# A change to a kernel

A Trainium2 kernel in Tile for eight cores. Each change is traced through the code before it is run; then its result is given, and at the end why.

## The reference

~~~python
import jax, jax.numpy as jnp
from jax import lax
import numpy as np
D_MODEL = 2048
BATCH = 1
SEQ = 512
DEPTH = 1
CHUNK = 64
N_MIXERS = 2
EPS = 1e-6
SSM_EXPAND = 2
D_INNER = SSM_EXPAND * D_MODEL
SSM_HEADDIM = 64
SSM_HEADS = D_INNER // SSM_HEADDIM
SSM_GROUPS = 8
SSM_HEADS_PER_GROUP = SSM_HEADS // SSM_GROUPS
SSM_STATE = 128
SSM_CONV = 4
SSD_CHUNK = CHUNK
CONV_DIM = D_INNER + 2 * SSM_GROUPS * SSM_STATE
SSM_IN = D_INNER + CONV_DIM + SSM_HEADS
DT_MIN = 1e-3
DT_MAX = 1e-1
POOL_EXPAND = 2
D_POOL = POOL_EXPAND * D_MODEL
POOL_WINDOWS = (2, 4, 8, 16)
POOL_GROUPS = len(POOL_WINDOWS)
POOL_GROUP_DIM = D_POOL // POOL_GROUPS
kernel_name = "hybrid_ssd_multiscale_pool_trunk"
def rmsnorm(x, g):
    xf = x.astype(jnp.float32)
    y = xf * lax.rsqrt(jnp.mean(xf * xf, axis=-1, keepdims=True) + EPS)
    return (y * g.astype(jnp.float32)).astype(x.dtype)
def causal_depthwise_conv(x, w, b):
    k_taps = w.shape[0]
    length = x.shape[1]
    xp = jnp.pad(x, ((0, 0), (k_taps - 1, 0), (0, 0)))
    y = b
    for k in range(k_taps):
        y = y + xp[:, k:k + length] * w[k]
    return y
def ssd_chunked_scan(xdt, a_dt, bm, cm):
    bsz, length, g, r, p = xdt.shape
    n = bm.shape[-1]
    n_chunks = length // SSD_CHUNK
    def to_chunks(t):
        t = t.reshape((bsz, n_chunks, SSD_CHUNK) + t.shape[2:])
        return jnp.moveaxis(t, 1, 0)
    mask = jnp.tril(jnp.ones((SSD_CHUNK, SSD_CHUNK), dtype=bool))[None, :, :, None, None]
    def step(state, inp):
        xc, ac, bc, cc = inp
        cs = jnp.cumsum(ac, axis=1)
        seg = cs[:, :, None] - cs[:, None, :]
        decay = jnp.exp(jnp.where(mask, seg, -jnp.inf))
        cb = jnp.einsum("blgn,bsgn->blsg", cc, bc)
        y_diag = jnp.einsum("blsg,blsgr,bsgrp->blgrp", cb, decay, xc)
        y_off = jnp.einsum("blgn,bgrpn,blgr->blgrp", cc, state, jnp.exp(cs))
        last = cs[:, -1]
        w_in = jnp.exp(last[:, None] - cs)
        new_state = state * jnp.exp(last)[..., None, None] + jnp.einsum(
            "bsgn,bsgr,bsgrp->bgrpn", bc, w_in, xc)
        return new_state, y_diag + y_off
    state0 = jnp.zeros((bsz, g, r, p, n), jnp.float32)
    _, ys = lax.scan(step, state0, (to_chunks(xdt), to_chunks(a_dt), to_chunks(bm), to_chunks(cm)))
    return jnp.moveaxis(ys, 0, 1).reshape(bsz, length, g, r, p)
def ssm_mixer(h, w_in, conv_w, conv_b, dt_bias, a_log, d_skip, norm_g, w_out):
    bsz, length, _ = h.shape
    g, r, p, n = SSM_GROUPS, SSM_HEADS_PER_GROUP, SSM_HEADDIM, SSM_STATE
    proj = h @ w_in
    z = proj[..., :D_INNER]
    xbc = proj[..., D_INNER:D_INNER + CONV_DIM]
    dt = proj[..., D_INNER + CONV_DIM:]
    xbc = jax.nn.silu(causal_depthwise_conv(xbc, conv_w, conv_b)).astype(jnp.float32)
    xs = xbc[..., :D_INNER].reshape(bsz, length, g, r, p)
    bm = xbc[..., D_INNER:D_INNER + g * n].reshape(bsz, length, g, n)
    cm = xbc[..., D_INNER + g * n:].reshape(bsz, length, g, n)
    dt = jax.nn.softplus(dt.astype(jnp.float32) + dt_bias.astype(jnp.float32))
    dt = dt.reshape(bsz, length, g, r)
    a = -jnp.exp(a_log.astype(jnp.float32)).reshape(g, r)
    y = ssd_chunked_scan(xs * dt[..., None], dt * a, bm, cm)
    y = y + d_skip.astype(jnp.float32).reshape(g, r, 1) * xs
    y = y.reshape(bsz, length, D_INNER) * jax.nn.silu(z.astype(jnp.float32))
    y = rmsnorm(y, norm_g)
    return y.astype(h.dtype) @ w_out
def pool_mixer(h, w_in, w_group, scale, w_out):
    bsz, length, _ = h.shape
    proj = h @ w_in
    u = proj[..., :D_POOL].astype(jnp.float32).reshape(bsz, length, POOL_GROUPS, POOL_GROUP_DIM)
    gate = proj[..., D_POOL:].astype(jnp.float32)
    cs = jnp.cumsum(u, axis=1)
    pos = jnp.arange(1, length + 1, dtype=jnp.int32)
    means = []
    for gi, win in enumerate(POOL_WINDOWS):
        c = cs[:, :, gi]
        shifted = jnp.pad(c, ((0, 0), (win, 0), (0, 0)))[:, :length]
        cnt = jnp.minimum(pos, win).astype(jnp.float32)[None, :, None]
        means.append((c - shifted) / cnt)
    mixed = jnp.stack(means, axis=2) - u
    mixed = jnp.einsum("blgc,gcd->blgd", mixed, w_group.astype(jnp.float32))
    mixed = mixed.reshape(bsz, length, D_POOL) * scale.astype(jnp.float32)
    y = mixed * jax.nn.silu(gate)
    return y.astype(h.dtype) @ w_out
def setup_float32(seed: int = 0) -> dict:
    key = jax.random.key(0)
    ks = jax.random.split(key, 20)
    n_a = (DEPTH + N_MIXERS - 1) // N_MIXERS
    n_b = DEPTH // N_MIXERS
    f32 = jnp.float32
    x = jax.random.normal(ks[0], (BATCH, SEQ, D_MODEL), f32)
    ln_g = 1.0 + 0.05 * jax.random.normal(ks[1], (DEPTH, D_MODEL), f32)
    final_g = 1.0 + 0.05 * jax.random.normal(ks[2], (D_MODEL,), f32)
    ssm_w_in = jax.random.normal(ks[3], (n_a, D_MODEL, SSM_IN), f32) * D_MODEL ** -0.5
    ssm_conv_w = jax.random.normal(ks[4], (n_a, SSM_CONV, CONV_DIM), f32) * SSM_CONV ** -0.5
    ssm_conv_b = 0.01 * jax.random.normal(ks[5], (n_a, CONV_DIM), f32)
    u_dt = jax.random.uniform(ks[6], (n_a, SSM_HEADS), f32)
    dt0 = jnp.exp(u_dt * (np.log(DT_MAX) - np.log(DT_MIN)) + np.log(DT_MIN))
    ssm_dt_bias = dt0 + jnp.log(-jnp.expm1(-dt0))
    ssm_a_log = jnp.log(jax.random.uniform(ks[7], (n_a, SSM_HEADS), f32, 1.0, 16.0))
    ssm_d = 1.0 + 0.1 * jax.random.normal(ks[8], (n_a, SSM_HEADS), f32)
    ssm_norm_g = 1.0 + 0.05 * jax.random.normal(ks[9], (n_a, D_INNER), f32)
    ssm_w_out = jax.random.normal(ks[10], (n_a, D_INNER, D_MODEL), f32) * D_INNER ** -0.5
    pool_w_in = jax.random.normal(ks[11], (n_b, D_MODEL, 2 * D_POOL), f32) * D_MODEL ** -0.5
    pool_w_group = jax.random.normal(ks[12], (n_b, POOL_GROUPS, POOL_GROUP_DIM, POOL_GROUP_DIM), f32) * POOL_GROUP_DIM ** -0.5
    pool_scale = 1.0 + 0.1 * jax.random.normal(ks[13], (n_b, D_POOL), f32)
    pool_w_out = jax.random.normal(ks[14], (n_b, D_POOL, D_MODEL), f32) * D_POOL ** -0.5
    return {"x": x, "ln_g": ln_g, "final_g": final_g,
            "ssm_w_in": ssm_w_in, "ssm_conv_w": ssm_conv_w, "ssm_conv_b": ssm_conv_b,
            "ssm_dt_bias": ssm_dt_bias, "ssm_a_log": ssm_a_log, "ssm_d": ssm_d,
            "ssm_norm_g": ssm_norm_g, "ssm_w_out": ssm_w_out,
            "pool_w_in": pool_w_in, "pool_w_group": pool_w_group,
            "pool_scale": pool_scale, "pool_w_out": pool_w_out}
def reference_float32(x, ln_g, final_g, ssm_w_in, ssm_conv_w, ssm_conv_b, ssm_dt_bias, ssm_a_log,
              ssm_d, ssm_norm_g, ssm_w_out, pool_w_in, pool_w_group, pool_scale, pool_w_out):
    for i in range(DEPTH):
        j = i // N_MIXERS
        hn = rmsnorm(x, ln_g[i])
        if i % N_MIXERS == 0:
            x = x + ssm_mixer(hn, ssm_w_in[j], ssm_conv_w[j], ssm_conv_b[j], ssm_dt_bias[j],
                              ssm_a_log[j], ssm_d[j], ssm_norm_g[j], ssm_w_out[j])
        else:
            x = x + pool_mixer(hn, pool_w_in[j], pool_w_group[j], pool_scale[j], pool_w_out[j])
    return rmsnorm(x, final_g)
_drawn_inputs = setup_float32
def setup_float32(seed=0):
    import zlib
    import numpy as np
    out = dict(_drawn_inputs(seed))
    spreads = {}
    factors = {'ssm_conv_b': 5.767}
    for name, (base, spread) in spreads.items():
        noise = np.random.default_rng([zlib.crc32(name.encode()), seed]).standard_normal(out[name].shape)
        drawn = base * np.exp(spread * noise) if base else spread * noise
        out[name] = __import__('jax').numpy.asarray(drawn.astype(out[name].dtype))
    for name, factor in factors.items():
        out[name] = (out[name] * factor).astype(out[name].dtype)
    return out
def setup_inputs():
    return {k: jnp.asarray(v).astype(jnp.bfloat16) for k, v in setup_float32(0).items()}
def reference(**inputs):
    out = reference_float32(**{k: v.astype(jnp.float32) for k, v in inputs.items()})
    return jax.tree.map(lambda v: v.astype(jnp.bfloat16), out)
~~~

## The kernel

This version passes the check below.

~~~python
from concourse import bass, mybir
BF = mybir.dt.bfloat16
F32 = mybir.dt.float32
ALU = mybir.AluOpType
ACTF = mybir.ActivationFunctionType
AX = mybir.AxisListType
EPS = 1e-6
D = 2048
T = 512
DI = 4096
KT = 16
W8 = ("core_a", "core_b", "hbm")
def input_shard_spec():
    return {
        "ssm_dt_bias": (None, W8),
        "ssm_a_log": (None, W8),
        "ssm_d": (None, W8),
        "ssm_norm_g": (None, W8),
        "ssm_w_out": (None, W8, None),
    }
def kernel(tc, ins, outs):
    nc = tc.nc
    out = outs[0]
    x = ins["x"]
    w_in = ins["ssm_w_in"]
    conv_w = ins["ssm_conv_w"]
    conv_b = ins["ssm_conv_b"]
    V, S, G, PE, SY = nc.vector, nc.scalar, nc.gpsimd, nc.tensor, nc.sync
    gpid = nc.gpsimd.partition_id()
    with tc.tile_pool(name="cst", bufs=1) as cst, \
         tc.tile_pool(name="wk", bufs=2) as wk, \
         tc.tile_pool(name="dram", bufs=1, space=bass.MemoryType.DRAM) as dram, \
         tc.tile_pool(name="ps", bufs=4, space=bass.MemoryType.PSUM) as ps:
        with tc.manual_schedule(engines={mybir.EngineType.PE, mybir.EngineType.Pool, mybir.EngineType.DVE, mybir.EngineType.Activation, mybir.EngineType.SP}):
            def sb(name, shape, dt=BF, tag=None):
                return cst.tile(shape, dt, name=name, tag=tag or name)
            def pA(name):
                return ps.tile([128, 512], F32, name=name, tag="A")
            def pB(name, shape=(128, 512), dt=F32):
                return ps.tile(list(shape), dt, name=name, tag="B")
            prow1 = sb("prow1", [16, 128])
            prow = sb("prow", [34, 128])
            hb = sb("hb", [128, 3, 8])
            xt = sb("xt", [128, 4, D], tag="t1")
            xv = x[0].rearrange("(a p) d -> p a d", p=128)
            wv = w_in[0].rearrange("(k p) n -> p k n", p=128)
            w_bc = sb("w_bc", [128, KT, 256])
            w_x = sb("w_x", [128, KT, 512], tag="t2")
            w_z = sb("w_z", [128, KT, 512])
            w_dt = sb("w_dt", [128, KT, 8])
            w_o = sb("w_o", [128, 4, D])
            S.dma_start(out=xt[:, :, 0:256], in_=xv[:, :, 0:256])
            SY.dma_start(out=prow1[:], in_=ins["ln_g"][0].rearrange("(k f) -> k f", f=128))
            pid = nc.sync.partition_id()
            def load_x(kg):
                SY.dma_start(out=xt[:, :, 512 * kg:512 * kg + 512], in_=xv[:, :, 512 * kg:512 * kg + 512])
            def load_wx(k0, k1):
                SY.dma_start(out=w_x[:, k0:k1, :], in_=wv[:, k0:k1, bass.ds(pid * 512 + 4096, 512)])
            load_wx(0, 2)
            SY.dma_start(out=xt[:, :, 256:512], in_=xv[:, :, 256:512])
            load_wx(2, 4)
            for kg in range(1, 4):
                load_x(kg)
                load_wx(4 * kg, 4 * kg + 4)
            for i, n in enumerate(("ssm_a_log", "ssm_dt_bias", "ssm_d")):
                SY.dma_start(out=hb[:, i, :], in_=ins[n][0:1, :].partition_broadcast(128))
            SY.dma_start(out=prow[30:34, :], in_=ins["ssm_norm_g"][0].rearrange("(k f) -> k f", f=128))
            SY.dma_start(out=w_dt[:], in_=wv[:, :, bass.ds(pid * 8 + 10240, 8)])
            for i in range(2):
                for kg in range(2):
                    ks = slice(8 * kg, 8 * kg + 8)
                    SY.dma_start(out=w_bc[:, ks, 128 * i:128 * i + 128],
                                 in_=wv[:, ks, bass.ds(pid * 128 + 8192 + 1024 * i, 128)])
            for kg in range(4):
                ks = slice(4 * kg, 4 * kg + 4)
                SY.dma_start(out=w_z[:, ks, :], in_=wv[:, ks, bass.ds(pid * 512, 512)])
            wov = ins["ssm_w_out"][0].rearrange("(k p) n -> p k n", p=128)
            for k in range(4):
                SY.dma_start(out=w_o[:, k, :], in_=wov[:, k, :])
            fg = sb("fg", [128, 256])
            xres = sb("xres", [128, 4, 256])
            for b in range(8):
                ps16, bs = slice(16 * b, 16 * b + 16), slice(256 * b, 256 * b + 256)
                SY.dma_start(out=fg[ps16, :], in_=ins["final_g"][bs].unsqueeze(0).partition_broadcast(16))
                SY.dma_start(out=xres[ps16, :, :],
                             in_=x[0].rearrange("(c q) d -> q c d", q=128)[bass.ds(pid * 16, 16), :, bs])
            ones = sb("ones", [128, 128])
            ident = sb("ident", [128, 128])
            U = sb("U", [128, 128])
            warm = sb("warm", [128, 512])
            V.memset(warm[:], 0.0)
            S.preload_act_table_set("natural_log_exp_and_others")
            G.memset(ones[:], 1.0)
            G.affine_select(out=ident[:], in_=ones[:], pattern=[[-1, 128]], compare_op=ALU.is_equal,
                            fill=0.0, base=0, channel_multiplier=1)
            for t in range(4):
                G.dma_start(out=prow[4 * t:4 * t + 4, :],
                            in_=conv_w[0, t, bass.ds(gpid * 512, 512)].rearrange("(k f) -> k f", f=128))
            G.dma_start(out=prow[16:20, :], in_=conv_w[0, :, bass.ds(gpid * 128 + 4096, 128)])
            G.dma_start(out=prow[20:24, :], in_=conv_w[0, :, bass.ds(gpid * 128 + 5120, 128)])
            G.dma_start(out=prow[24:28, :], in_=conv_b[0, bass.ds(gpid * 512, 512)].rearrange("(k f) -> k f", f=128))
            G.dma_start(out=prow[28:29, :], in_=conv_b[0:1, bass.ds(gpid * 128 + 4096, 128)])
            G.dma_start(out=prow[29:30, :], in_=conv_b[0:1, bass.ds(gpid * 128 + 5120, 128)])
            G.affine_select(out=U[:], in_=ones[:], pattern=[[1, 128]], compare_op=ALU.is_ge,
                            fill=0.0, base=0, channel_multiplier=-1)
            Ls = sb("Ls", [128, 128])
            G.affine_select(out=Ls[:], in_=ones[:], pattern=[[-1, 128]], compare_op=ALU.is_gt,
                            fill=0.0, base=0, channel_multiplier=1)
            epsc = sb("epsc", [128, 1], F32)
            G.memset(epsc[:], EPS)
            sel = sb("sel", [128, 2, 16])
            selz = sb("selz", [128, 3, 16])
            s16 = sb("s16", [128, 16], F32)
            comb = sb("comb", [128, 8, 16], F32)
            def consts():
                V.tensor_reduce(out=s16[:], in_=ident[:].rearrange("q (r p) -> q p r", p=16), axis=AX.X, op=ALU.add)
                V.memset(selz[:], 0.0)
                V.tensor_copy(sel[:, 0, :], s16[:])
                V.tensor_copy(sel[:, 1, :], s16[:])
                V.tensor_copy(selz[:, 1, :], s16[:])
                V.tensor_scalar(comb[:, 0, :], s16[:], 1.0 / D, None, ALU.mult)
                V.tensor_copy(comb[:, 1:8, :], comb[:, 0:1, :].to_broadcast([128, 7, 16]))
            wps = pB("wps")
            for _ in range(5):
                PE.matmul(wps[:], warm[:, 0:128], warm[:], start=True, stop=True)
            p1 = pB("p1", (128, 16), BF)
            PE.transpose(p1[:], prow1[:], ident[0:16, 0:16])
            lng = sb("lng", [128, 16], F32)
            V.tensor_copy(lng[:], p1[:])
            for _ in range(1):
                PE.matmul(wps[:], warm[:, 0:128], warm[:], start=True, stop=True)
            def taps(i):
                if i < 4:
                    return [cwh[:, 4 * t + i:4 * t + i + 1] for t in range(4)], cwh[:, 24 + i:25 + i]
                o = 16 + 4 * (i - 4)
                return [cwh[:, o + t:o + t + 1] for t in range(4)], cwh[:, 28 + i - 4:29 + i - 4]
            hT = sb("hT", [128, KT, T])
            accs = [pA("accx") for _ in range(4)]
            ssq = sb("ssq", [128, 4, 4], F32)
            xsq = sb("xsq", [128, 512], BF)
            xsq2 = sb("xsq2", [128, 512], BF)
            def stats(kg):
                for a in range(4):
                    xa = xt[:, a, 512 * kg:512 * kg + 512]
                    if a % 2 == 0:
                        S.activation(xsq[:], xa, ACTF.Square, accum_out=ssq[:, a, kg:kg + 1])
                    else:
                        V.scalar_tensor_tensor(xsq2[:], xa, 1.0, xa, ALU.mult, ALU.mult,
                                               accum_out=ssq[:, a, kg:kg + 1])
            pc = sb("pc", [128, 34], F32)
            cwh = sb("cwh", [128, 30], F32)
            rhl = sb("rhl", [128, 2, 4])
            rb_ps = pB("rb_ps")
            def rstd_bcast():
                for a in range(4):
                    for i in range(2):
                        PE.matmul(rb_ps[:, 128 * a:128 * a + 128], rhl[:, i, a:a + 1].to_broadcast([128, 128]), ident[:],
                                  start=(i == 0), stop=(i == 1))
            rstd = sb("rstd", [128, 4], F32)
            rstd_b = sb("rstd_b", [128, T], F32)
            rstd_h = sb("rstd_h", [128, T], F32)
            def xT(k):
                tp = pB("tp", (128, 512), BF)
                for a in range(4):
                    PE.transpose(tp[:, 128 * a:128 * a + 128], xt[:, a, 128 * k:128 * k + 128], ident[:])
                if k % 2 == 1:
                    S.activation(hT[:, k, :], tp[:], ACTF.Copy, scale=lng[:, k:k + 1])
                else:
                    V.tensor_scalar(hT[:, k, :], tp[:], lng[:, k:k + 1], None, ALU.mult)
            def xmm(k, i):
                PE.matmul(accs[i][:], w_x[:, k, 128 * i:128 * i + 128], hT[:, k, :], start=(k == 0), stop=(k == KT - 1))
            def token_rstd():
                V.tensor_reduce(out=rstd[:], in_=ssq[:], axis=AX.X, op=ALU.add)
                S.activation(rstd[:], rstd[:], ACTF.Ln, scale=1.0 / D, bias=epsc[:])
                S.activation(rstd[:], rstd[:], ACTF.Exp, scale=-0.5)
                V.tensor_copy(rhl[:, 0, :], rstd[:])
                V.tensor_tensor(rhl[:, 1, :], rstd[:], rhl[:, 0, :], ALU.subtract)
            hbf = sb("hbf", [128, 3, 8], F32)
            aneg = sb("aneg", [128, 8], F32)
            Dc = sb("Dc", [128, 4], F32)
            def params():
                pp = pB("pp", (128, 34), BF)
                PE.transpose(pp[:], prow[:], ident[0:34, 0:34])
                V.tensor_copy(pc[:], pp[:])
                V.tensor_scalar(cwh[:], pc[:, 0:30], 0.5, None, ALU.mult)
                V.tensor_copy(hbf[:], hb[:])
                S.activation(aneg[:], hbf[:, 0, :], ACTF.Exp)
                V.tensor_scalar(aneg[:], aneg[:], -1.0, None, ALU.mult)
                for h in range(2):
                    V.tensor_copy(Dc[64 * h:64 * h + 64, :], hbf[64 * h:64 * h + 64, 2, h::2])
            lead = {0: [0, 1], 1: [2, 3], 3: [4], 4: [5], 5: [6], 6: [7, 8], 7: [9], 8: [10, 11], 9: [12], 10: [13, 14], 11: [15]}
            for k in range(12):
                for t in lead.get(k, []):
                    xT(t)
                for i in range(4):
                    xmm(k, i)
                if k in (3, 5, 7, 9):
                    stats((k - 3) // 2)
                if k == 4:
                    consts()
                if k == 8:
                    params()
                if k == 10:
                    token_rstd()
            rstd_bcast()
            V.tensor_copy(rstd_b[:], rb_ps[:])
            for k in range(12, 16):
                xmm(k, 0)
            xs = [sb(f"xs{i}", [128, T]) for i in range(6)]
            xsD = sb("xsD", [128, 4, T])
            class Conv:
                def __init__(self, i):
                    self.i = i
                    self.w, self.b = taps(i)
                def xr(self, acc):
                    self.x = wk.tile([128, T + 4], BF, name="xr")
                    V.memset(self.x[:, 0:3], 0.0)
                    V.tensor_tensor(self.x[:, 3:3 + T], acc[:], rstd_b[:], ALU.mult)
                    self.t0 = wk.tile([128, T], F32, name="t0")
                    S.activation(self.t0[:], self.x[:, 0:T], ACTF.Identity, bias=self.b, scale=self.w[0])
                def s(self, t):
                    V.scalar_tensor_tensor(self.t0[:], self.x[:, t:t + T], self.w[t], self.t0[:], ALU.mult, ALU.add)
                def th(self):
                    self.h = wk.tile([128, T], F32, name="th")
                    S.activation(self.h[:], self.t0[:], ACTF.Tanh)
                def fin(self):
                    V.scalar_tensor_tensor(xs[self.i][:], self.h[:], 1.0, self.t0[:], ALU.add, ALU.mult)
                def skip(self):
                    S.activation(xsD[:, self.i, :], xs[self.i][:], ACTF.Copy, scale=Dc[:, self.i:self.i + 1])
            cx = [Conv(i) for i in range(4)]
            cB, cC = Conv(4), Conv(5)
            Bm, Cm = xs[4], xs[5]
            cx[0].xr(accs[0])
            dps = pB("dps", (128, 4, 8))
            for c in range(4):
                for k in range(KT):
                    PE.matmul(dps[:, c, :], hT[:, k, 128 * c:128 * c + 128], w_dt[:, k, :],
                              start=(k == 0), stop=(k == KT - 1))
            d1 = sb("d1", [128, 4, 8], F32)
            d2 = sb("d2", [128, 4, 8], F32)
            dtv = sb("dtv", [128, 4, 8], F32)
            abf = sb("abf", [128, 4, 8])
            cx[0].s(1)
            V.tensor_tensor(d1[:], dps[:], rstd[:].unsqueeze(2).to_broadcast([128, 4, 8]), ALU.mult)
            V.tensor_tensor(d1[:], d1[:], hbf[:, 1, :].unsqueeze(1).to_broadcast([128, 4, 8]), ALU.add)
            V.scalar_tensor_tensor(d2[:], d1[:], -1.0, d1[:], ALU.mult, ALU.min)
            S.activation(d2[:], d2[:], ACTF.Exp)
            S.activation(d2[:], d2[:], ACTF.Ln, bias=1.0)
            cx[0].s(2)
            V.scalar_tensor_tensor(dtv[:], d1[:], 0.0, d2[:], ALU.max, ALU.add)
            for k in range(12, 16):
                xmm(k, 1)
            cx[0].s(3)
            V.tensor_tensor(abf[:], dtv[:], aneg[:].unsqueeze(1).to_broadcast([128, 4, 8]), ALU.mult)
            cx[0].th()
            cx[1].xr(accs[1])
            for k in range(12, 16):
                xmm(k, 2)
            cx[2].xr(accs[2])
            cx[0].fin()
            for k in range(12, 16):
                xmm(k, 3)
            ewl = sb("ewl", [128, 2, 4, 8], F32)
            wts = sb("wts", [128, 6, 8], F32)
            cbm = sb("cbm", [128, 4, 128])
            Bt = sb("Bt", [128, 4, 128])
            Wl = [sb(f"Wl{c}", [128, 8, 128]) for c in range(2)]
            def decay_pre1():
                for c in range(2):
                    G.tensor_tensor(Wl[c][:], Ls[:].unsqueeze(1).to_broadcast([128, 8, 128]),
                                    abf[:, c, :].unsqueeze(2).to_broadcast([128, 8, 128]), ALU.mult)
            ecr = sb("ecr", [24, 128])
            ecd = dram.tile([24, 128], BF, name="ecd")
            ec = sb("ec", [128, 24 * 128])
            cst32 = sb("cst32", [24, 128], F32)
            cs3 = sb("cs3", [128, 16], F32)
            csd = dram.tile([16, 128], F32, name="csd")
            csb = sb("csb", [128, 16 * 128], F32)
            def decay_cs():
                cps = pB("cps", (128, 3, 32))
                ab32 = abf[:].rearrange("p c r -> p (c r)")
                PE.matmul(cps[:, 0, :], Ls[:], ab32, start=True, stop=True)
                PE.matmul(cps[:, 1, :], ones[:], ab32, start=True, stop=True)
                PE.matmul(cps[:, 2, :], U[:], ab32, start=True, stop=True)
                cst = pB("cst", (24, 128))
                PE.matmul(cst[:], abf[:, 1:4, :].rearrange("p c r -> p (c r)"), U[:], start=True, stop=True)
                S.activation(ewl[:].rearrange("p a c r -> p a (c r)"), cps[:, 0:2, :], ACTF.Exp)
                S.activation(ecr[:], cst[:], ACTF.Exp)
                S.copy(cst32[:], cst[:])
                S.copy(cs3[:], cps[:, 2, 16:32])
                SY.dma_start(out=ecd[:, :], in_=ecr[:])
                SY.dma_start(out=csd[:, :], in_=cst32[8:24, :])
                SY.dma_start(out=ec[:], in_=ecd[:, :].rearrange("r l -> (r l)").unsqueeze(0).partition_broadcast(128))
                SY.dma_start(out=csb[:], in_=csd[:, :].rearrange("r l -> (r l)").unsqueeze(0).partition_broadcast(128))
            def decayS(c, eng):
                for r in range(8 * c - 16, 8 * c - 8):
                    eng.tensor_scalar(csb[:, 128 * r:128 * r + 128], csb[:, 128 * r:128 * r + 128], cs3[:, r:r + 1], 0.0,
                                      ALU.subtract, ALU.min)
            def decayE(c):
                decs[c] = M[c]
                S.activation(decs[c][:].rearrange("p r l -> p (r l)"), csb[:, 1024 * (c - 2):1024 * (c - 1)], ACTF.Exp)
            def state_weights():
                V.tensor_copy(wts[:, 0, :], ewl[:, 0, 0, :])
                V.tensor_copy(wts[:, 2, :], ewl[:, 0, 1, :])
                V.tensor_copy(wts[:, 5, :], ewl[:, 0, 2, :])
                V.tensor_tensor(wts[:, 1, :], ewl[:, 0, 0, :], ewl[:, 1, 1, :], ALU.mult)
                V.tensor_tensor(wts[:, 3:5, :], wts[:, 1:3, :], ewl[:, 1, 2:3, :].to_broadcast([128, 2, 8]), ALU.mult)
            def decay_pre2():
                cbp = pB("cbp", (128, 4, 128))
                for c in range(4):
                    sl = slice(128 * c, 128 * c + 128)
                    PE.matmul(cbp[:, c, :], Bm[:, sl], Cm[:, sl], start=True, stop=True)
                btp = pB("btp", (128, 4, 128), BF)
                for c in range(4):
                    PE.transpose(btp[:, c, :], Bm[:, 128 * c:128 * c + 128], ident[:])
                S.copy(Bt[:], btp[:])
                V.tensor_tensor(cbm[:], cbp[:], U[:].unsqueeze(1).to_broadcast([128, 4, 128]), ALU.mult)
            M = [sb(f"M{c}", [128, 8, 128]) for c in range(4)]
            Ce = [None] + [sb(f"Ce{c}", [128, 8, 128]) for c in range(1, 4)]
            decs = {}
            def decayA(c, h):
                if h == 0:
                    decs[c] = sb(f"dec{c}", [128, 8, 128])
                hs = slice(4 * h, 4 * h + 4)
                sg = pB("sg", (128, 4, 128))
                for q in range(4):
                    PE.matmul(sg[:, q, :], Wl[c][:, 4 * h + q, :], U[:], start=True, stop=True)
                S.activation(decs[c][:, hs, :], sg[:], ACTF.Exp)
            def decayM(c, eng=G):
                eng.tensor_tensor(M[c][:], decs[c][:], cbm[:, c, :].unsqueeze(1).to_broadcast([128, 8, 128]), ALU.mult)
            def decayB(c, eng=V):
                eng.tensor_tensor(Ce[c][:], ec[:, 1024 * (c - 1):1024 * c].rearrange("p (r l) -> p r l", r=8),
                                Cm[:, 128 * c:128 * c + 128].unsqueeze(1).to_broadcast([128, 8, 128]), ALU.mult)
            xdt = sb("xdt", [128, 4, 4, 128])
            xdw = sb("xdw", [128, 6, 4, 128])
            def xpose(i):
                xp = pB("xp", (128, 4, 2, 64), BF)
                for c in range(4):
                    PE.transpose(xp[:, c].rearrange("p h d -> p (h d)"), xs[i][:, 128 * c:128 * c + 128], ident[:])
                V.tensor_tensor(xdt[:, :, i, :].rearrange("p c (h d) -> p c h d", h=2), xp[:],
                                dtv[:, :, 2 * i:2 * i + 2].unsqueeze(3).to_broadcast([128, 4, 2, 64]), ALU.mult)
                for v, n in ((0, 1), (1, 2), (3, 3)):
                    G.tensor_tensor(xdw[:, v:v + n, i, :].rearrange("p c (h d) -> p c h d", h=2),
                                    xdt[:, 0:n, i, :].rearrange("p c (h d) -> p c h d", h=2),
                                    wts[:, v:v + n, 2 * i:2 * i + 2].unsqueeze(3).to_broadcast([128, n, 2, 64]), ALU.mult)
            def proj(w, i, name, alloc, mid={}):
                acc = alloc(name)
                for k in range(KT):
                    if k in mid:
                        mid[k]()
                    PE.matmul(acc[:], w[:, k, 128 * i:128 * i + 128], hT[:, k, :], start=(k == 0), stop=(k == KT - 1))
                return acc
            def zproj(c, mid={}):
                acc = pA("accz")
                sl = slice(128 * c, 128 * c + 128)
                for i in range(4):
                    for k in range(KT):
                        if (i, k) in mid:
                            mid[i, k]()
                        PE.matmul(acc[:, 128 * i:128 * i + 128], w_z[:, k, 128 * i:128 * i + 128], hT[:, k, sl],
                                  start=(k == 0), stop=(k == KT - 1))
                return acc
            us = [sb(f"us{c}", [128, 4, 128]) for c in range(4)]
            sq = [sb(f"sq{c}", [128, 4, 128]) for c in range(4)]
            sz = sb("sz", [128, 4, 4, 128])
            zt = {}
            def gate_zA(c, acc):
                zr = wk.tile([128, 4, 128], BF, name="zr")
                V.tensor_tensor(zr[:], acc[:].rearrange("p (i l) -> p i l", i=4),
                                rstd_h[:, 128 * c:128 * c + 128].unsqueeze(1).to_broadcast([128, 4, 128]), ALU.mult)
                zt[c] = zr
                if c < 3:
                    gate_zT(c)
            def gate_zT(c):
                th = wk.tile([128, 4, 128], BF, name="zth")
                S.activation(th[:], zt[c][:], ACTF.Tanh)
                zt[c] = zt[c], th
            def gate_zB(c):
                zr, th = zt[c]
                V.scalar_tensor_tensor(sz[:, c], th[:], 1.0, zr[:], ALU.add, ALU.mult)
            Sb = [None] + [sb(f"Sb{c}", [128, 8, 64]) for c in range(1, 4)]
            def states():
                v = 0
                for c in range(1, 4):
                    up = pB("up")
                    for e in range(c):
                        PE.matmul(up[:], Bt[:, e, :], xdw[:, v].rearrange("p a b -> p (a b)"), start=(e == 0), stop=(e == c - 1))
                        v += 1
                    S.copy(Sb[c][:].rearrange("p r d -> p (r d)"), up[:])
            def ychunk(c):
                yp = pA("yp")
                for i in range(4):
                    for h in range(2):
                        r = 2 * i + h
                        o = yp[64 * h:64 * h + 64, 128 * i:128 * i + 128]
                        PE.matmul(o, xdt[:, c, i, 64 * h:64 * h + 64], M[c][:, r, :], start=True, stop=(c == 0))
                        if c > 0:
                            PE.matmul(o, Sb[c][:, r, :], Ce[c][:, r, :], start=False, stop=True)
                yD = wk.tile([128, 4, 128], BF, name="yD")
                sl = slice(128 * c, 128 * c + 128)
                V.tensor_tensor(yD[:], yp[:].rearrange("p (i l) -> p i l", i=4), xsD[:, :, sl], ALU.add)
                yDs[c] = yD
            yDs = {}
            def gate_y(c):
                V.tensor_tensor(us[c][:], yDs[c][:], sz[:, c], ALU.mult)
                S.activation(sq[c][:], us[c][:], ACTF.Square)
            def pair(a, b, t):
                a.s(t)
                b.s(t)
            wb = [w_bc[:, :, 128 * i:128 * i + 128] for i in range(2)]
            decay_pre1()
            G.tensor_scalar(w_o[:, 0, :], w_o[:, 0, :], pc[:, 30:31], None, ALU.mult)
            pair(cx[1], cx[2], 1)
            aB = proj(wb[0], 0, "accbc", pA, {8: decay_cs})
            cx[0].skip()
            cx[1].s(2)
            state_weights()
            cx[2].s(2)
            decayA(0, 0)
            cx[1].s(3)
            cx[1].th()
            cx[2].s(3)
            cx[2].th()
            cx[1].fin()
            cB.xr(aB)
            cx[2].fin()
            cx[3].xr(accs[3])
            def m1():
                decayA(0, 1)
            def m2():
                decayA(1, 0)
                cx[1].skip()
                pair(cB, cx[3], 1)
            aC = proj(wb[1], 0, "accbc", pA, {4: m1, 10: m2})
            xpose(0)
            pair(cB, cx[3], 2)
            def m3():
                decayA(1, 1)
                S.mul(rstd_h[:], rstd_b[:], 0.5)
            def m4():
                xpose(1)
                cB.s(3)
                cB.th()
                cx[3].s(3)
                cx[3].th()
                cC.xr(aC)
            def m5():
                cB.fin()
                cx[3].fin()
                cx[2].skip()
                cC.s(1)
            z0 = zproj(0, {(0, 12): m3, (1, 12): m4, (3, 0): m5})
            xpose(2)
            decayS(2, G)
            cC.s(2)
            cC.s(3)
            cC.th()
            gate_zA(0, z0)
            cC.fin()
            def m6():
                cx[3].skip()
            def m7():
                xpose(3)
                gate_zB(0)
            def m8():
                decay_pre2()
                decayE(2)
                decayM(0, V)
                decayM(1)
                decayB(2, G)
                decayM(2)
            z1 = zproj(1, {(1, 0): m6, (2, 4): m7})
            gate_zA(1, z1)
            def m9():
                V.tensor_scalar(w_o[:, 3, :], w_o[:, 3, :], pc[:, 33:34], None, ALU.mult)
            def m10():
                V.tensor_scalar(w_o[:, 2, :], w_o[:, 2, :], pc[:, 32:33], None, ALU.mult)
                for h in range(2):
                    hs = slice(1024 * h, 1024 * h + 1024)
                    S.activation(w_o[:, 1, hs], w_o[:, 1, hs], ACTF.Copy, scale=pc[:, 31:32])
            z2 = zproj(2, {(1, 0): m8, (1, 12): m9, (2, 12): m10})
            ychunk(0)
            gate_y(0)
            decayB(1)
            states()
            gate_zA(2, z2)
            gate_zB(1)
            gate_zB(2)
            decayB(3)
            S.preload_act_table_set("natural_log_exp_and_others")
            WD = D + 2
            recv = sb("recv", [128, 4, WD], tag="t2")
            every = sb("every", [128, 4, D], tag="t1")
            ssg = sb("ssg", [128, 4, 8], F32)
            fins = [sb(f"fin{c}", [128, 256]) for c in range(4)]
            with tc.collective(replica_groups=[list(range(8))],
                               shared_outs=[recv[:], every[:], ssg[:]], sems=16) as cc:
                selv = sel[:].rearrange("q a b -> q (a b)")
                selh = [selz[:, 1:3, :].rearrange("q a b -> q (a b)"), selz[:, 0:2, :].rearrange("q a b -> q (a b)")]
                pts = {}
                fs = {}
                incs = {}
                def send(c, lo, hi, last):
                    inc = cc.remote_dma_broadcast_einops(recv[:, c, lo:hi], pts[c][:, lo:hi], remote_sem=cc.sems[8 if c == 3 and last else c],
                                                         rearrange="R (S p) f -> S (R p) f")
                    if c == 3 and last:
                        cc.wait_inc(cc.sems[8], inc, acquire=[recv[:, c, lo:hi]])
                        return
                    incs[c] = incs.get(c, 0) + inc
                    if last:
                        cc.wait_inc(cc.sems[c], incs[c], acquire=[recv[:, c, 0:D] if c == 3 else recv[:, c, :]])
                def outproj(c, n, hook=None, hook2=None):
                    if n == 0:
                        pts[c] = wk.tile([128, WD], BF, name="pt")
                    pt = pts[c]
                    if n == (1 if c == 3 else 2):
                        sp = pB("sp", (128, 1))
                        for k in range(4):
                            PE.matmul(sp[:], sq[c][:, k, :], ones[:, 0:1], start=(k == 0), stop=(k == 3))
                        V.tensor_copy(pt[:, D:D + 1], sp[:])
                        V.tensor_tensor(pt[:, D + 1:D + 2], sp[:], pt[:, D:D + 1], ALU.subtract)
                    if c == 3 and n == 3:
                        for h in range(2):
                            op = pA("op")
                            cs_ = slice(1536 + 256 * h, 1792 + 256 * h)
                            for k in range(4):
                                PE.matmul(op[:, 0:256], us[c][:, k, :], w_o[:, k, cs_], start=(k == 0), stop=(k == 3))
                            if h == 0:
                                hook()
                            (S.copy if h == 0 else V.tensor_copy)(pt[:, cs_], op[:, 0:256])
                        hook2()
                    else:
                        op = pA("op")
                        for k in range(4):
                            PE.matmul(op[:], us[c][:, k, :], w_o[:, k, 512 * n:512 * n + 512], start=(k == 0), stop=(k == 3))
                            if k == 1 and hook:
                                hook()
                        (S.copy if n % 2 == 0 else V.tensor_copy)(pt[:, 512 * n:512 * n + 512], op[:])
                    if n == 1:
                        send(c, 0, 1024, False)
                        if c == 3:
                            inc = cc.remote_dma_broadcast_einops(recv[:, c, D:D + 2], pt[:, D:D + 2], remote_sem=cc.sems[4],
                                                                 rearrange="R (S p) f -> S (R p) f")
                            cc.wait_inc(cc.sems[4], inc, acquire=[recv[:, c, D:D + 2]])
                    if c == 3 and n == 2:
                        send(c, 1024, 1536, False)
                        cc.wait_inc(cc.sems[c], incs[c], acquire=[recv[:, c, 0:1536]])
                    if n == 3:
                        send(c, 1536 if c == 3 else 1024, D if c == 3 else WD, True)
                def row_scale(c):
                    s_ = pB("s_", (128, 4))
                    for j in range(4):
                        for i in range(2):
                            PE.matmul(s_[32 * j:32 * j + 32, 0:1], selv, recv[:, c, D + i:D + i + 1],
                                      start=(i == 0), stop=(i == 1))
                    sr = wk.tile([128, 1], F32, name="sr")
                    S.activation(sr[:], s_[:, 0:1], ACTF.Ln, scale=1.0 / DI, bias=epsc[:])
                    S.activation(sr[:], sr[:], ACTF.Exp, scale=-0.5)
                    return sr
                def gathered(c, ts, js=range(4)):
                    for t in ts:
                        for h in range(2):
                            for j in js:
                                lo = 512 * j + 256 * h
                                PE.matmul(t[32 * j:32 * j + 32, :], selh[h], recv[:, c, lo:lo + 256], start=(h == 0), stop=(h == 1))
                ob = sb("ob", [128, 2, D], tag="hT")
                late_t = {}
                def late(c, sr, f, ps=slice(0, 128)):
                    if c not in late_t:
                        late_t[c] = wk.tile([128, 1], F32, name="ssum"), wk.tile([128, 256], F32, name="rr")
                    ssum, rr = late_t[c]
                    def p0():
                        V.scalar_tensor_tensor(rr[ps, :], f[ps, :], sr[ps, :], xres[ps, c, :], ALU.mult, ALU.add)
                    def p1():
                        S.activation(xsq[ps, 0:256], rr[ps, :], ACTF.Square, accum_out=ssum[ps, :])
                        V.tensor_tensor(fins[c][ps, :], rr[ps, :], fg[ps, :], ALU.mult)
                    def rows(j0, j1, m):
                        ev = every[:, c, 512 * j0:512 * j1]
                        inc = cc.remote_dma_broadcast_einops(ev, fins[c][32 * j0:32 * j1, :], remote_sem=cc.sems[m],
                                                             repeat="R (b p) f -> S (R p) (b f)", sizes={"b": 2 * (j1 - j0)})
                        cc.wait_inc(cc.sems[m], inc, acquire=[ev])
                    def sums():
                        inc = cc.remote_dma_broadcast_einops(ssg[:, c, :], ssum[:], remote_sem=cc.sems[9 + c],
                                                             repeat="R (b p) f -> S (R p) (b f)", sizes={"b": 8})
                        cc.wait_inc(cc.sems[9 + c], inc, acquire=[ssg[:, c, :]])
                    return p0, p1, rows, sums
                def early(c, sr, f):
                    ssum = wk.tile([128, 1], F32, name="ssum")
                    rr = wk.tile([128, 256], F32, name="rr")
                    rg = wk.tile([128, 256], BF, name="rg")
                    V.scalar_tensor_tensor(rr[:], f[:], sr[:], xres[:, c, :], ALU.mult, ALU.add)
                    S.activation(xsq[:, 0:256], rr[:], ACTF.Square, accum_out=ssum[:])
                    V.tensor_tensor(rg[:], rr[:], fg[:], ALU.mult)
                    return ssum, rg
                def early_out(c, ssum, rg):
                    s2 = pB("s2", (128, 1))
                    PE.matmul(s2[:], comb[:].rearrange("q a b -> q (a b)"), ssum[:], start=True, stop=True)
                    rs = wk.tile([128, 1], F32, name="rs")
                    S.activation(rs[:], s2[:], ACTF.Ln, bias=epsc[:])
                    S.activation(rs[:], rs[:], ACTF.Exp, scale=-0.5)
                    V.tensor_scalar(fins[c][:], rg[:], rs[:], None, ALU.mult)
                    inc = cc.remote_dma_broadcast_einops(every[:, c, :], fins[c][:], remote_sem=cc.sems[5 + c],
                                                         repeat="R (b p) f -> S (R p) (b f)", sizes={"b": 8})
                    cc.wait_inc(cc.sems[5 + c], inc, acquire=[every[:, c, :]])
                    for j in range(4):
                        js = slice(512 * j, 512 * j + 512)
                        SY.dma_start(out=out[0, 128 * c:128 * c + 128, js], in_=every[:, c, js])
                def row_norm(c):
                    rs = wk.tile([128, 1], F32, name="rs")
                    V.tensor_reduce(out=rs[:], in_=ssg[:, c, :], axis=AX.X, op=ALU.add)
                    S.activation(rs[:], rs[:], ACTF.Ln, scale=1.0 / D, bias=epsc[:])
                    S.activation(rs[:], rs[:], ACTF.Exp, scale=-0.5)
                    return rs
                def scale_rows(c, rs, j):
                    js = slice(512 * j, 512 * j + 512)
                    V.tensor_scalar(ob[:, c % 2, js], every[:, c, js], rs[:], None, ALU.mult)
                def store(c, j0, j1):
                    js = slice(512 * j0, 512 * j1)
                    SY.dma_start(out=out[0, 128 * c:128 * c + 128, js], in_=ob[:, c % 2, js])
                def y(c):
                    ychunk(c)
                    gate_y(c)
                def comb_hook(c):
                    sr = row_scale(c)
                    f = pB("f", (128, 256))
                    gathered(c, (f,))
                    held = early(c, sr, f)
                    return lambda: early_out(c, *held)
                outproj(0, 0)
                outproj(0, 1, lambda: y(1))
                outproj(0, 2)
                outproj(0, 3)
                outproj(1, 0)
                decayS(3, V)
                decayE(3)
                outproj(1, 1, lambda: y(2))
                outproj(1, 2)
                outproj(1, 3)
                held = {}
                def first(c):
                    held[c] = comb_hook(c)
                z3 = zproj(3, {(0, 4): lambda: first(0), (1, 12): lambda: (held[0](), decayM(3, V)), (2, 6): lambda: first(1)})
                gate_zA(3, z3)
                outproj(2, 0, lambda: held[1]())
                gate_zT(3)
                S.preload_act_table_set("natural_log_exp_and_others")
                outproj(2, 1)
                ychunk(3)
                outproj(2, 2)
                gate_zB(3)
                gate_y(3)
                outproj(2, 3)
                outproj(3, 0)
                outproj(3, 1)
                outproj(3, 2)
                sr2 = row_scale(2)
                f2 = pB("f", (128, 256))
                gathered(2, (f2,))
                parts2 = late(2, sr2, f2)
                outproj(3, 3, lambda: parts2[0](), lambda: parts2[1]())
                parts2[3]()
                parts2[2](0, 2, 7)
                parts2[2](2, 4, 15)
                sr3 = row_scale(3)
                f3 = pB("f", (128, 256))
                gathered(3, (f3,), range(3))
                parts3 = late(3, sr3, f3, slice(0, 96))
                f4 = pB("f", (128, 256))
                gathered(3, (f4,), (3,))
                parts4 = late(3, sr3, f4, slice(96, 128))
                parts3[0]()
                parts3[1]()
                parts3[2](0, 2, 13)
                rs2 = row_norm(2)
                parts4[0]()
                scale_rows(2, rs2, 0)
                store(2, 0, 1)
                parts4[1]()
                parts4[3]()
                parts4[2](2, 4, 14)
                scale_rows(2, rs2, 1)
                store(2, 1, 2)
                scale_rows(2, rs2, 2)
                store(2, 2, 3)
                rs3 = row_norm(3)
                scale_rows(2, rs2, 3)
                store(2, 3, 4)
                for j in range(2):
                    scale_rows(3, rs3, j)
                    store(3, j, j + 1)
                scale_rows(3, rs3, 2)
                scale_rows(3, rs3, 3)
                store(3, 2, 4)
~~~

## The check

Each version is built for the chip and then run in the instruction-level simulator with its race detector on. The run must end, and the outputs must be finite and agree with the reference within bounds. A version can fail by a data race, a semaphore race, a deadlock, NaN or inf, wrong values, a read of memory that it has not written, or a refusal by the build. The simulator fills memory that was never written with NaN and refuses most reads of bytes that still belong to an earlier tile. Tile gives a tile its slot at its first write; tiles of one tag take their slots in the order in which the code first writes them, while other ready work may be reordered; a deadlock over slots is found when the kernel is built.

## Change 1, to the kernel above

~~~diff
--- before.py
+++ after.py
@@ -79,11 +79,12 @@
                 SY.dma_start(out=w_o[:, k, :], in_=wov[:, k, :])
             fg = sb("fg", [128, 256])
             xres = sb("xres", [128, 4, 256])
-            for b in range(8):
-                ps16, bs = slice(16 * b, 16 * b + 16), slice(256 * b, 256 * b + 256)
-                SY.dma_start(out=fg[ps16, :], in_=ins["final_g"][bs].unsqueeze(0).partition_broadcast(16))
-                SY.dma_start(out=xres[ps16, :, :],
-                             in_=x[0].rearrange("(c q) d -> q c d", q=128)[bass.ds(pid * 16, 16), :, bs])
+            def late_loads():
+                for b in range(8):
+                    ps16, bs = slice(16 * b, 16 * b + 16), slice(256 * b, 256 * b + 256)
+                    SY.dma_start(out=fg[ps16, :], in_=ins["final_g"][bs].unsqueeze(0).partition_broadcast(16))
+                    SY.dma_start(out=xres[ps16, :, :],
+                                 in_=x[0].rearrange("(c q) d -> q c d", q=128)[bass.ds(pid * 16, 16), :, bs])
             ones = sb("ones", [128, 128])
             ident = sb("ident", [128, 128])
             U = sb("U", [128, 128])
@@ -275,7 +276,7 @@
             cst32 = sb("cst32", [24, 128], F32)
             cs3 = sb("cs3", [128, 16], F32)
             csd = dram.tile([16, 128], F32, name="csd")
-            csb = sb("csb", [128, 16 * 128], F32)
+            csb = [None, None] + [sb(f"csb{c}", [128, 8 * 128], F32) for c in (2, 3)]
             def decay_cs():
                 cps = pB("cps", (128, 3, 32))
                 ab32 = abf[:].rearrange("p c r -> p (c r)")
@@ -287,18 +288,20 @@
                 S.activation(ewl[:].rearrange("p a c r -> p a (c r)"), cps[:, 0:2, :], ACTF.Exp)
                 S.activation(ecr[:], cst[:], ACTF.Exp)
                 S.copy(cst32[:], cst[:])
-                S.copy(cs3[:], cps[:, 2, 16:32])
+                S.mul(cs3[:], cps[:, 2, 16:32], -1.0)
                 SY.dma_start(out=ecd[:, :], in_=ecr[:])
                 SY.dma_start(out=csd[:, :], in_=cst32[8:24, :])
-                SY.dma_start(out=ec[:], in_=ecd[:, :].rearrange("r l -> (r l)").unsqueeze(0).partition_broadcast(128))
-                SY.dma_start(out=csb[:], in_=csd[:, :].rearrange("r l -> (r l)").unsqueeze(0).partition_broadcast(128))
-            def decayS(c, eng):
-                for r in range(8 * c - 16, 8 * c - 8):
-                    eng.tensor_scalar(csb[:, 128 * r:128 * r + 128], csb[:, 128 * r:128 * r + 128], cs3[:, r:r + 1], 0.0,
-                                      ALU.subtract, ALU.min)
-            def decayE(c):
+                for c in (2, 3):
+                    if c == 3:
+                        SY.dma_start(out=ec[:], in_=ecd[:, :].rearrange("r l -> (r l)").unsqueeze(0).partition_broadcast(128))
+                    SY.dma_start(out=csb[c][:], in_=csd[8 * c - 16:8 * c - 8, :].rearrange("r l -> (r l)")
+                                 .unsqueeze(0).partition_broadcast(128))
+                late_loads()
+            def decayE(c, h):
                 decs[c] = M[c]
-                S.activation(decs[c][:].rearrange("p r l -> p (r l)"), csb[:, 1024 * (c - 2):1024 * (c - 1)], ACTF.Exp)
+                for r in range(4 * h, 4 * h + 4):
+                    b = 8 * (c - 2) + r
+                    S.activation(M[c][:, r, :], csb[c][:, 128 * r:128 * r + 128], ACTF.Exp, bias=cs3[:, b:b + 1])
             def state_weights():
                 V.tensor_copy(wts[:, 0, :], ewl[:, 0, 0, :])
                 V.tensor_copy(wts[:, 2, :], ewl[:, 0, 1, :])
@@ -327,7 +330,11 @@
                     PE.matmul(sg[:, q, :], Wl[c][:, 4 * h + q, :], U[:], start=True, stop=True)
                 S.activation(decs[c][:, hs, :], sg[:], ACTF.Exp)
             def decayM(c, eng=G):
-                eng.tensor_tensor(M[c][:], decs[c][:], cbm[:, c, :].unsqueeze(1).to_broadcast([128, 8, 128]), ALU.mult)
+                cb = cbm[:, c, :].unsqueeze(1).to_broadcast([128, 8, 128])
+                if c < 2:
+                    eng.tensor_tensor(M[c][:], decs[c][:], cb, ALU.mult)
+                else:
+                    eng.scalar_tensor_tensor(M[c][:], M[c][:], 1.0, cb, ALU.min, ALU.mult)
             def decayB(c, eng=V):
                 eng.tensor_tensor(Ce[c][:], ec[:, 1024 * (c - 1):1024 * c].rearrange("p (r l) -> p r l", r=8),
                                 Cm[:, 128 * c:128 * c + 128].unsqueeze(1).to_broadcast([128, 8, 128]), ALU.mult)
@@ -445,13 +452,13 @@
                 cx[3].th()
                 cC.xr(aC)
             def m5():
+                decayE(2, 0)
                 cB.fin()
                 cx[3].fin()
                 cx[2].skip()
                 cC.s(1)
             z0 = zproj(0, {(0, 12): m3, (1, 12): m4, (3, 0): m5})
             xpose(2)
-            decayS(2, G)
             cC.s(2)
             cC.s(3)
             cC.th()
@@ -459,16 +466,15 @@
             cC.fin()
             def m6():
                 cx[3].skip()
+                decayE(2, 1)
             def m7():
                 xpose(3)
                 gate_zB(0)
             def m8():
                 decay_pre2()
-                decayE(2)
                 decayM(0, V)
                 decayM(1)
                 decayB(2, G)
-                decayM(2)
             z1 = zproj(1, {(1, 0): m6, (2, 4): m7})
             gate_zA(1, z1)
             def m9():
@@ -487,7 +493,6 @@
             gate_zB(1)
             gate_zB(2)
             decayB(3)
-            S.preload_act_table_set("natural_log_exp_and_others")
             WD = D + 2
             recv = sb("recv", [128, 4, WD], tag="t2")
             every = sb("every", [128, 4, D], tag="t1")
@@ -629,10 +634,12 @@
                 outproj(0, 0)
                 outproj(0, 1, lambda: y(1))
                 outproj(0, 2)
+                decayM(2, V)
                 outproj(0, 3)
+                S.preload_act_table_set("natural_log_exp_and_others")
+                decayE(3, 0)
                 outproj(1, 0)
-                decayS(3, V)
-                decayE(3)
+                decayE(3, 1)
                 outproj(1, 1, lambda: y(2))
                 outproj(1, 2)
                 outproj(1, 3)
~~~

### Trace

**Step 1. The diff, in order.**
- The `fg`/`xres` loads move into `late_loads()`, called at the end of `decay_cs`; same SP queue.
- `csb`: one `[128, 2048]` F32 tile becomes `csb2` and `csb3`, each `[128, 1024]`.
- `cs3` now holds the negated cumulative sums, read from `cps` (tag "B").
- The broadcasts become: `csb[2]` from `csd` rows 0:8, then `ec`, then `csb[3]` from rows 8:16.
- `decayS` is gone. `decayE(c, h)` is four `Exp` activations with `bias=cs3[:, b:b+1]`.
- `decayM` for c of 2 and 3 takes the minimum with 1.0, then multiplies by `cbm`.
- Calls move: `decayE(2,0)` to `m5`, `decayE(2,1)` to `m6`, `decayM(2, V)` after `outproj(0, 2)`, `decayE(3,0)` and `decayE(3,1)` around `outproj(1, 0)`.
- One table preload moves later.

**Step 2. Late loads.** Is `fg` or `xres` read before it is written? `decay_cs` runs as hook 8 of `proj(wb[0], ...)`. The first readers are in `early`: `xres[:, c, :]` and `fg[:]`, reached through `first(0)` inside `zproj(3)`. For b=0 the rows are 0:16 and for b=7 they are 112:128, so eight trips cover all 128 partitions. `pid` was read on SP before the first use. The definition precedes the call, and Tile's semaphores tie the readers to the DMAs. Nothing is left unwritten.

**Step 3. Split of csb.** Old bytes were 2048 × 4 = 8192 per partition; new are 2 × 4096 = 8192, so space does not grow. For c=2 the DRAM slice is `csd[0:8, :]`, 1024 elements; for c=3 it is `csd[8:16, :]`. `cst32[8:24, :]` fills `csd`: `abf[:, 1:4, :]` gives 24 rows, of which 8:16 are chunk 2 and 16:24 chunk 3. The index mapping is right.

The read of `csd` after its write is a DRAM tile dependency. Two DMAs on one queue are not ordered by the queue, as the Trainium skill says on its DMA page, so the wait must be a completion semaphore. `csd` is a pool tile and Tile generates that wait from its access history.

**Step 4. Bias columns.** `cps[:, 2, 16:32]` is columns (c=2, r=0..7) and (c=3, r=0..7). `b = 8 * (c - 2) + r` is 0 for c=2, r=0; 3 for c=2, h=0's last trip; 15 for c=3, r=7. `csb[c][:, 128*r:...]` uses the local r, from 0:128 to 896:1024. The value is csb + (−cs[s]) = cs[l] − cs[s], with s on the partition. The sign agrees with the old subtraction. A `[128,1]` F32 SBUF bias is legal for an activation, and `S.mul` from PSUM by −1.0 writes SBUF. These operands close as legal.

**Step 5. Order of decay, mask and use.** Is `cbm` ready for `decayM(2, V)`? `decay_pre2` is in `m8`, during `zproj(2)`; `decayM(2, V)` comes after `outproj(0, 2)`. `decayE(2,0)` in `m5` and `decayE(2,1)` in `m6` fill `M[2]` rows 0:4 and 4:8 before that. `ychunk(2)` reads `M[2]` in the hook of `outproj(1, 1)`. For chunk 3, both halves finish before `zproj(3)`, where hook (1, 12) runs `decayM(3, V)`, and `ychunk(3)` follows. With `decayS` removed, only DMA and ACT feed `M`, so no wait is orphaned.

Could the in-order queues cycle? `decayE(2,0)` waits for `csb[2]`, whose DMA needs `cst32`, copied earlier on ACT. The SP DMAs ahead of it are loads into tiles with their own first writes. The waits go backward only.

`V.scalar_tensor_tensor(M[c][:], M[c][:], 1.0, cb, ALU.min, ALU.mult)` is an elementwise write over its own input with identical addresses, in bf16 SBUF; `gate_zB` already uses the 3-D form. Only V is passed for c of 2 and 3.

**Step 6. Table sets.** Is `Exp` without a preload a problem? `decayE(2, *)` falls amid `Tanh`. The Trainium skill's activation page says the back end places a load before every activation that needs one, so a moved preload alters cost only.

**Step 7. Range of the exponent.** Before, `ALU.subtract, ALU.min` with 0.0 held the argument at or below zero before `Exp`. Now the full 128 × 128 square is exponentiated, the acausal half included. There s > l and cs[l] − cs[s] is the positive sum of |a·dt| over tokens l+1..s. The worst entry is l=0, s=127: 127 terms.

How large can it be? From the reference, a is drawn from 1 to 16 and dt0 log-uniformly from 0.001 to 0.1; the projected dt has spread near 1 (hn near unit, weights scaled by `D_MODEL ** -0.5`). The mean of softplus is about 1.65·dt0 for small dt0, so the sum is near 127 × 1.65 × dt0 × a ≈ 210·dt0·a. F32 and bf16 overflow past about 88.7, which needs dt0·a above about 0.42. For a=16 that is dt0 above 0.026. Averaged over both draws, some 14 percent of heads qualify, about nine of 64. For a=14 and dt0=0.08 the sum is about 235.

So `M[c]` holds +Inf in the acausal corner for several heads, on several cores, in chunks 2 and 3.

**Step 8. Does the later minimum close it?** min(Inf, 1.0) = 1.0, and `cbm` there is zero through `U`, so 1.0 × 0 = 0. No NaN is born and the final values would be right. However, the activation's own output, written to `M[2]` in `m5`, is infinite. The clamp repairs what is stored after the infinity exists. The list of failures counts NaN or inf, on the way included; whether every instruction's result is tested is not in the printed lines.

**Step 9. Weighing.** Loads, indices, space, order and tables all close. One event is near certain on every schedule: `Exp` overflows in `decayE(2, 0)` or its siblings, since the clamp now follows the exponential. If intermediate results must be finite, it stops there; if only outputs count, the minimum saves it. The forecast leans to an infinity met on the way, with real doubt.

Verdict before the run: it produces NaN or inf (chance of passing: 42 in 100).

### Result

The version produced NaN or inf.

~~~text
concourse.bass_interp.WorkerFailure: Worker process crashed during simulation: 1 (exit code 1), 2 (exit code 1), 4 (exit code 1), 5 (exit code 1), 6 (exit code 1), 7 (exit code 1), 8 (exit code 1)
Worker 1 raised bass_rust.NonfiniteError: dt.float32@csb2_527_set:[[1024, 128], [1, 128]]_acted has 203 nonfinite elements, 1.239013671875%
(The other workers' errors are in this exception's `raised`, and on stderr.)
~~~

## Trying a fix

Step 7 found it. Worker 1's message puts 203 infinities, 1.239 percent of one 128 by 128 block, in the activation result on `csb2`; `csb3` shares the slip. The acausal argument must be lowered before `Exp`. `decayE` prepares both tiles and keeps the bias form.

~~~diff
--- before.py
+++ after.py
@@ -300,4 +300,7 @@
             def decayE(c, h):
                 decs[c] = M[c]
+                if h == 0:
+                    cv = csb[c][:].rearrange("p (r l) -> p r l", r=8)
+                    V.scalar_tensor_tensor(cv, Ls[:].unsqueeze(1).to_broadcast([128, 8, 128]), -10000.0, cv, ALU.mult, ALU.add)
                 for r in range(4 * h, 4 * h + 4):
                     b = 8 * (c - 2) + r
~~~

`Ls` is one exactly where s > l, so those arguments become about -10000 plus a few hundred and `Exp` gives zero. Causal entries gain only zero, and the later minimum still bounds rounding at the diagonal. No tile is added. V now waits for `csb[2]` and `csb[3]`, whose SP loads depend only on earlier ACT copies, so no cycle appears. The risks are the broadcast first operand and a second fault hidden behind the first. Chance of passing: 86 in 100.

The patched version passed the check.

The run confirms that masking before `Exp` cures the fault; the patched version was not run on a chip. The bias form and split stay. Chunks 2 and 3 each gain a Vector pass that their exponentials wait for. "203 infinities": the message says "nonfinite". "depend only on earlier ACT copies": `S.activation(ecr[:], cst[:], ACTF.Exp)` and the DRAM stores also stand ahead.

## Why change 1 failed

The rule is that an activation's own result must be finite, whatever later lines make of it; it comes from the run's message. Before the change, `ALU.subtract, ALU.min` with 0.0 in `decayS` held every argument at or below zero ahead of `Exp`.

On a chip only the checker objects: by the code, `ALU.min` with 1.0 turns +Inf into 1.0, and `cbm`, masked by `U`, is zero there (not run).

The trace in hindsight. The forecast before the first run was right. Step 7 decided it: 127 terms, 127 × 1.65 ≈ 210, a threshold near 0.42 and about nine heads of 64 all recount. Three side claims in step 5 do not hold. "only DMA and ACT feed `M`": DMA fills `csb`, ACT writes `M[2]`, and `decayM(2, V)` rewrites it on the Vector engine. "both halves finish before `zproj(3)`": they are only written earlier in the code; no printed line makes the start of `zproj(3)` wait for the second half, and the data dependence orders `decayM(3, V)`. "The SP DMAs ahead of it are loads into tiles with their own first writes": `SY.dma_start(out=ecd[:, :], in_=ecr[:])` and the write of `csd` also stand ahead of the load of `csb[2]`. They are stores to DRAM tiles that wait for ACT's results, which are written earlier on ACT than `decayE(2, 0)`, so they close no cycle. "The waits go backward only" was asserted, not traced. The result settles step 8's doubt: an activation's result is tested, and a later clamp does not excuse it. The patched version adds waits on the Vector engine for `csb[2]` and `csb[3]`, and its run ended without a deadlock.

To carry over. When a change moves a clamp or mask from before an `Exp` to after it, bound the argument over the masked half too, since this simulator rejects an infinite activation result even if later lines remove it.
